# A change to a kernel

A Trainium2 kernel in raw Bass. Each change is traced through the code before it is run; then its result is given, and at the end why.

## The inputs

From the reference program:

~~~python
D_MODEL = 1024
BATCH = 1
SEQ = 256
DEPTH = 2
RNN_WIDTH = D_MODEL // 2
RNN_BLOCKS = 8
RNN_BLOCK = RNN_WIDTH // RNN_BLOCKS
CONV_WIDTH = 4
RGLRU_C = 8.0
ATTN_HEADS = 4
ATTN_HEAD_DIM = 64
ATTN_V_DIM = 2 * ATTN_HEAD_DIM
QK_WIDTH = ATTN_HEADS * 2 * ATTN_HEAD_DIM
ATTN_WIDTH = ATTN_HEADS * ATTN_V_DIM
ROPE_THETA = 10000.0
Q_BLOCK = 128
NEG_INF = -1e30
SSM_WIDTH = D_MODEL // 2
SSM_GROUP = 16
SSM_GROUPS = SSM_WIDTH // SSM_GROUP
SSM_STATE = 64
N_BRANCH = 3
IN_SPLITS = (RNN_WIDTH, 2 * RNN_WIDTH, 2 * RNN_WIDTH + QK_WIDTH, 2 * RNN_WIDTH + 2 * QK_WIDTH, 2 * RNN_WIDTH + 2 * QK_WIDTH + ATTN_WIDTH, 2 * RNN_WIDTH + 2 * QK_WIDTH + ATTN_WIDTH + SSM_WIDTH)
IN_COLS = IN_SPLITS[-1] + N_BRANCH * D_MODEL
N_GROUPS = 4
EXPERTS_PER_GROUP = 8
TOP_K_FINE = 2
EXPERT_FF = D_MODEL // 2
kernel_name = 'hybrid_rglru_diffattn_s5_hmoe'
~~~

The reference program's inputs, by name, type and shape:

~~~text
x: float32 [1, 256, 1024]
positions: int32 [1, 256]
mix_norm_g: float32 [2, 1024]
w_in: float32 [2, 1024, 6144]
conv_w: float32 [2, 4, 512]
conv_b: float32 [2, 512]
rg_wa: float32 [2, 8, 64, 64]
rg_ba: float32 [2, 512]
rg_wx: float32 [2, 8, 64, 64]
rg_bx: float32 [2, 512]
rg_lambda: float32 [2, 512]
lam_q1: float32 [2, 64]
lam_k1: float32 [2, 64]
lam_q2: float32 [2, 64]
lam_k2: float32 [2, 64]
subln_g: float32 [2, 128]
ssm_lambda_re: float32 [2, 32, 64]
ssm_lambda_im: float32 [2, 32, 64]
ssm_b_re: float32 [2, 32, 64, 16]
ssm_b_im: float32 [2, 32, 64, 16]
ssm_c_re: float32 [2, 32, 16, 64]
ssm_c_im: float32 [2, 32, 16, 64]
ssm_d: float32 [2, 32, 16]
ssm_log_dt: float32 [2, 32]
ssm_glu_w: float32 [2, 512, 512]
ssm_glu_b: float32 [2, 512]
proj_rnn: float32 [2, 512, 1024]
proj_attn: float32 [2, 512, 1024]
proj_ssm: float32 [2, 512, 1024]
w_out: float32 [2, 1024, 1024]
ffn_norm_g: float32 [2, 1024]
router_coarse_w: float32 [2, 1024, 4]
router_coarse_b: float32 [2, 4]
router_fine_w: float32 [2, 1024, 32]
router_fine_b: float32 [2, 32]
expert_w1: float32 [2, 4, 8, 1024, 512]
expert_w3: float32 [2, 4, 8, 1024, 512]
expert_w2: float32 [2, 4, 8, 512, 1024]
final_norm_g: float32 [1024]
~~~

## The kernel

This version passes the check below. Parts that the changes do not touch are left out, as marked.

~~~python
from contextlib import ExitStack
import concourse.bass as bass
from concourse import mybir
F32 = mybir.dt.float32
I32 = mybir.dt.int32
ALU = mybir.AluOpType
ACT = mybir.ActivationFunctionType
AX = mybir.AxisListType.X
ds = bass.ds
P = 128
DEPTH = 2
D = 1024
KD = D // P
SEQ = 256
TT = SEQ // P
W = 512
KW = W // P
GATE0 = 6 * W
HEADS = 4
HD = 64
HALF = HD // 2
JT = 16
NS = 64
GI = 16
NEXP = 32
PAIRS = NEXP // 2
SLOTS = 64
FF = 512
MAX_PASSES = SEQ // SLOTS
UNITS = 6
PAIR_UNITS = 12
UNIT = 2048
MIX_UNITS = 36
MIX_FILLS = MIX_UNITS // UNITS
C_ID, C_TRI, C_MASK, C_I64, C_I32, C_FREQ, C_LINIT, C_ONEM = 0, 128, 256, 384, 448, 480, 512, 514
C_COLS = 516
R_DT, R_RE, R_IM, R_MIXG, R_FFNG, R_CW, R_CB, R_BA, R_BX, R_LAM, R_D, R_GLUB, R_SUB = (
    0, 16, 32, 48, 56, 64, 80, 84, 88, 92, 96, 100, 104)
R_ROWS = 105
PROJ_UNIT, GLU_UNIT, OUT_UNIT = (24, 28, 30), 26, 32
PARAM_ROWS = (
    (R_MIXG, "mix_norm_g", 8), (R_RE, "ssm_lambda_re", 16), (R_IM, "ssm_lambda_im", 16), (R_FFNG, "ffn_norm_g", 8),
    (R_CW, "conv_w", 16), (R_CB, "conv_b", 4), (R_BA, "rg_ba", 4), (R_BX, "rg_bx", 4), (R_LAM, "rg_lambda", 4),
    (R_D, "ssm_d", 4), (R_GLUB, "ssm_glu_b", 4), (R_SUB, "subln_g", 1))
N_ROWS = 1 + len(PARAM_ROWS)
N_PARAMS = 32
MAGIC = 12582912.0
INV_2PI = 0.15915494309189535
PI = 3.141592502593994
PI_2A, PI_2B, PI_2C = 6.28125, 0.0019350051879882812, 3.0199159819567e-07
def mixer_units():
    units = []
    for c in (0, 5, 1, 2, 3, 4):
        units += [("in", c * W, kh) for kh in range(2)]
    for c in range(6):
        units += [("in", GATE0 + c * W, kh) for kh in range(2)]
    units += [("proj", 0, h) for h in range(2)]
    units += [("glu", 0, 0), ("glu", 1, 0)]
    units += [("proj", b, h) for b in (1, 2) for h in range(2)]
    units += [("out", h, kh) for h in range(2) for kh in range(2)]
    assert len(units) == MIX_UNITS
    return units
def hybrid_kernel(nc, a, consts, out):
    ctx = ExitStack()
    with ctx:
        def sb(name, shape, dt=F32):
            return ctx.enter_context(nc.sbuf_tensor(name, shape, dt))
        def sem(name):
            return ctx.enter_context(nc.semaphore(name))
# ... lines 70 to 72 left out
        xT = sb("xT", [P, KD, SEQ])
# ... lines 74 to 76 left out
        gates = flat_arena[:, 0:3 * D * TT].rearrange("p (t n) -> p t n", t=TT)
        qkv = flat_arena[:, 6144:6144 + 3 * W * TT].rearrange("p (t n) -> p t n", t=TT)
# ... lines 79 to 83 left out
        kT = sb("kT", [P, HEADS, SEQ])
        work = sb("work", [P, 4, 4 * SEQ])
        tcos = sb("tcos", [P, 4, SEQ])
        tsin = sb("tsin", [P, 4, SEQ])
        bcos = sb("bcos", [P, JT, 32])
        bsin = sb("bsin", [P, JT, 32])
        attn_e = sb("attn_e", [P, 2, SEQ])
        attn_w = sb("attn_w", [P, SEQ])
        attn_wT = sb("attn_wT", [P, 2, P])
        attn_o = sb("attn_o", [P, TT, W])
        raw = sb("raw", [P, P])
        ldt = sb("ldt", [16, 2])
        col = sb("col", [P, P])
# ... lines 97 to 110 left out
        small = sb("small", [P, 160])
# ... lines 112 to 120 left out
        ps = ctx.enter_context(nc.psum_tensor("ps", [P, 8, 512], F32))
        ident = cst[:, C_ID:C_ID + P]
# ... lines 123 to 131 left out
        unit_used = [sem(f"unit_used{i}") for i in range(PAIR_UNITS)]
        rows_ready, params_ready = sem("rows_ready"), sem("params_ready")
        arena_free = sem("arena_free")
        fill_paced = sem("fill_paced")
# ... lines 136 to 139 left out
        layer_sems = []
        def lsem(name):
            s = sem(name)
            layer_sems.append(s)
            return s
# ... lines 145 to 149 left out
        raw_dt = lsem("raw_dt")
        b_turned, b_copied = lsem("b_turned"), lsem("b_copied")
        c_turned, c_copied = lsem("c_turned"), lsem("c_copied")
        ss_ready, var_ready, root_ready = lsem("ss_ready"), lsem("var_ready"), lsem("root_ready")
        xn_ready, xn_turned, xT_ready = lsem("xn_ready"), lsem("xn_turned"), lsem("xT_ready")
        chunk_out = lsem("chunk_out")
        turned, turn_copied = lsem("turned"), lsem("turn_copied")
        fn_asked, fn_served = lsem("fn_asked"), lsem("fn_served")
        sp_ready = lsem("sp_ready")
        conv_ready, rgate_done, rgate_out = lsem("conv_ready"), lsem("rgate_done"), lsem("rgate_out")
        rg_root, gelu_g, yrnn_ready = lsem("rg_root"), lsem("gelu_g"), lsem("yrnn_ready")
        rope_ready = lsem("rope_ready")
        score_done, w_ready = lsem("score_done"), lsem("w_ready")
        prob_in, prob_ready = lsem("prob_in"), lsem("prob_ready")
        wT_done, wT_out, o_done, o_out = lsem("wT_done"), lsem("wT_out"), lsem("o_done"), lsem("o_out")
# ... lines 165 to 184 left out
        units = mixer_units()
        def unit(u):
            v = ring[:, u, :] if u < UNITS else arena[:, u - UNITS, :]
            return v.rearrange("p (k n) -> p k n", n=W)
        def mixer_fill(i, l, p0):
            return l * MIX_FILLS + p0 * PAIRS + i // UNITS
        def pair_fill(u, l, g):
            return (l + 1) * MIX_FILLS + g if u < UNITS else g
        def used_in_mixer(eng, i, l, p0):
            eng.wait_ge(unit_used[i % UNITS], mixer_fill(i, l, p0) + 2)
        def used_in_pair(eng, u, l, g):
            eng.wait_ge(unit_used[u], pair_fill(u, l, g) + 2)
        block = ctx.enter_context(nc.Block())
        @block.sync
        def _(sp):
# ... lines 200 to 206 left out
            def one(ap, l):
                v = ap[ds(l, 1)]
                names = " ".join("bcdef"[:len(v.shape) - 1])
                return v.rearrange(f"a {names} -> (a {names.split()[0]}) {' '.join(names.split()[1:])}")
            sp.dma_start(cst[:, :], consts).then_inc(start_ready, 16)
            sp.dma_start(x[:, :, :], a["x"].rearrange("b (t p) d -> (b p) t d", p=P)).then_inc(start_ready, 16)
            with nc.allow_non_contiguous_dma(reason="one position per partition"):
# ... lines 214 to 216 left out
            with sp.Fori(0, DEPTH) as l:
                p0 = sp.value_load(passes[0:1, 0:1], min_val=0, max_val=MAX_PASSES * DEPTH)
                loads = [0]
                def load(dst, src):
                    loads[0] += 1
                    sp.dma_start(dst, src).then_inc(params_ready, 16)
                def rows(r, name, n):
                    v = a[name][ds(l, 1)]
                    names = "b c d"[:2 * len(v.shape) - 3]
                    sp.dma_start(raw[r:r + n, :], v.rearrange(f"a {names} -> (a {names})").rearrange("(n p) -> n p", p=P))\
                      .then_inc(rows_ready, 16)
                def fill(u, before, src, paced=False):
                    sp.wait_ge(unit_used[u], before + 1)
                    if paced:
                        sp.sem_inc(fill_paced, 1)
                    src = src.rearrange("a p k n -> (a p) k n")
                    sp.dma_start(unit(u)[:, 0:src.shape[1], :], src).then_inc(ring_ready[u], 16)
                def mixer_units_from(first, end):
                    for i in range(first, end):
                        name, b, c = units[i]
                        if name == "in":
                            src = w_in[ds(l, 1), c, :, :, b:b + W]
                        elif name == "proj":
                            src = proj[b][ds(l, 1), :, :, c * W:(c + 1) * W]
                        elif name == "glu":
                            src = glu[ds(l, 1), b]
                        else:
                            src = w_out[ds(l, 1), c, :, :, b * W:(b + 1) * W]
                        fill(i % UNITS, mixer_fill(i, l, p0), src, paced=(i == 0))
                with nc.allow_non_contiguous_dma(reason="small parameters"):
                    sp.dma_start(ldt[:, :], a["ssm_log_dt"][ds(l, 1)].rearrange("a (j h) -> (a j) h", h=2)).then_inc(rows_ready, 16)
                    for row in PARAM_ROWS:
                        rows(*row)
# ... lines 250 to 273 left out
                def fill_pair(p, i):
                    g = p * PAIRS + i
                    u = 0
                    for w in (w1, w3):
                        for kh in range(2):
                            for e in range(2):
                                if u == UNITS:
                                    sp.wait_ge(arena_free, l + 1)
                                fill(u, pair_fill(u, l, g), w[ds(l * NEXP + i * 2 + e, 1), kh])
                                u += 1
                    for h in range(2):
                        for e in range(2):
                            fill(u, pair_fill(u, l, g), w2[ds(l * NEXP + i * 2 + e, 1), :, :, h * W:(h + 1) * W])
                            u += 1
                with sp.Fori(0, PAIRS) as i:
                    fill_pair(p0, i)
                sp.wait_ge(passes_sp, 1)
                sp.sem_clear(passes_sp)
                p1 = sp.value_load(passes[0:1, 0:1], min_val=0, max_val=MAX_PASSES * DEPTH)
                with sp.If(p0 + 1 < p1):
                    with sp.Fori(p0 + 1, p1) as p:
                        with sp.Fori(0, PAIRS) as i:
                            fill_pair(p, i)
            sp.wait_ge(layer_out, DEPTH)
            sp.dma_start(gates[:, 0, 0:D], a["final_norm_g"].to_broadcast([P, D])).then_inc(final_g_ready, 16)
            sp.wait_ge(out_ready, 1)
            sp.dma_start(out.rearrange("b (t p) d -> (b p) t d", p=P), stage[:, :, :]).then_inc(stored, 16)
            sp.wait_ge(stored, 16)
        @block.tensor
        def _(pe):
            for u in range(PAIR_UNITS):
                pe.nop().then_inc(unit_used[u], 1)
            pe.wait_ge(start_ready, 64)
            pe.wait_ge(zeroed, 1)
            with pe.Fori(0, DEPTH) as l:
# ... lines 309 to 312 left out
                pe.wait_ge(raw_dt, 1)
                pe.transpose(ps[:, 6, 0:R_ROWS], raw[0:R_ROWS, :], ident[0:R_ROWS, 0:R_ROWS]).then_inc(param_cols, 1)
                def turn_x():
                    for k in range(KD):
                        for t in range(TT):
                            mm = pe.transpose(ps[:, k // 2, (k % 2) * SEQ + t * P:(k % 2) * SEQ + (t + 1) * P],
                                              stage[:, t, k * P:(k + 1) * P], ident)
                    return mm
                pe.wait_ge(xn_ready, 1)
                turn_x().then_inc(xn_turned, 1)
                def turn_bc():
                    pe.wait_ge(params_ready, (l + 1) * (16 * N_PARAMS))
                    for n in range(2):
                        for k in range(KW):
                            v = bnat[:, n, 4 * k:4 * k + 4, :].rearrange("p j c -> p (j c)")
                            mm = pe.transpose(ps[:, 4 + n, k * P:(k + 1) * P], v, ident)
                    mm.then_inc(b_turned, 1)
                    pe.wait_ge(col_copied, 1)
                    for n in range(2):
                        for k in range(KW):
                            mm = pe.transpose(ps[:, 6 + n, k * P:(k + 1) * P], cdup[:, n, k, :], ident)
                    mm.then_inc(c_turned, 1)
                def unit_ready(i):
                    pe.wait_ge(ring_ready[i % UNITS], (mixer_fill(i, l, p0) + 1) * 16)
                def in_part(c, kh, t):
                    i = 2 * c + kh
                    if t == 0:
                        if kh == 0 and c >= 2:
                            pe.wait_ge(chunk_out, c - 1)
                        unit_ready(i)
                    for k in range(4):
                        kk = 4 * kh + k
                        mm = pe.matmul(ps[:, 2 * (c % 2) + t, :], xT[:, kk, t * P:(t + 1) * P], unit(i % UNITS)[:, k, :],
                                       start=(kk == 0), stop=(kk == KD - 1))
                    if t == TT - 1:
                        mm.then_inc(unit_used[i % UNITS], 1)
                def in_half(c, kh):
                    for t in range(TT):
                        in_part(c, kh, t)
                def turn_chunk(n, src, wait_chunk):
                    pe.wait_ge(wait_chunk[0], wait_chunk[1])
                    if n >= 1:
                        pe.wait_ge(turn_copied, n)
                    for k in range(KW):
                        for t in range(TT):
                            mm = pe.transpose(ps[:, 6 + k // 2, (k % 2) * SEQ + t * P:(k % 2) * SEQ + (t + 1) * P],
                                              src(t, k), ident)
                    mm.then_inc(turned, 1)
                def staged(c):
                    return lambda t, k: stage[:, t, (c % 2) * W + k * P:(c % 2) * W + (k + 1) * P]
                def rgate(n, wt):
                    if n == 0:
                        pe.wait_ge(conv_ready, 1)
                        pe.wait_ge(turn_copied, 2)
                    else:
                        pe.wait_ge(rgate_out, 1)
                    for k in range(KW):
                        mm = pe.matmul(ps[:, 6 + k // 2, (k % 2) * SEQ:(k % 2 + 1) * SEQ], wt[:, k, :],
                                       work[:, 0, k * SEQ:(k + 1) * SEQ], start=True, stop=True)
                    mm.then_inc(rgate_done, 1)
                def scores(n):
                    h, t = divmod(n, TT)
                    if n == 0:
                        pe.wait_ge(turn_copied, 5)
                    else:
                        pe.wait_ge(wT_out, n)
                        pe.wait_ge(o_out, n)
                    for c in range(2):
                        mm = pe.matmul(ps[:, 6 + c, 0:(t + 1) * P], qT[64 * c:64 * c + 64, h, t * P:(t + 1) * P],
                                       kT[64 * c:64 * c + 64, h, 0:(t + 1) * P], start=True, stop=True)
                    mm.then_inc(score_done, 1)
                def turn_w(n):
                    h, t = divmod(n, TT)
                    pe.wait_ge(w_ready, n + 1)
                    for k in range(t + 1):
                        mm = pe.transpose(ps[:, 6, k * P:(k + 1) * P], attn_w[:, k * P:(k + 1) * P], ident)
                    mm.then_inc(wT_done, 1)
                def attend(n):
                    h, t = divmod(n, TT)
                    pe.wait_ge(wT_out, n + 1)
                    for k in range(t + 1):
                        mm = pe.matmul(ps[:, 7, 0:P], attn_wT[:, k, :], qkv[:, k, 2 * W + h * P:2 * W + (h + 1) * P],
                                       start=(k == 0), stop=(k == t))
                    mm.then_inc(o_done, 1)
                def bu(m):
                    if m == 0:
                        pe.wait_ge(b_copied, 1)
                        pe.wait_ge(turn_copied, 2)
                    else:
                        pe.wait_ge(bu_read, m)
                    if m >= 2:
                        pe.wait_ge(y_read, m // 2)
                    for j in (2 * m, 2 * m + 1):
                        k, q = divmod(j, 4)
                        for n in range(2):
                            mm = pe.matmul(ps[:, 4 + j % 2, n * SEQ:(n + 1) * SEQ], bmat[32 * q:32 * q + 32, n, k, :],
                                           uT[32 * q:32 * q + 32, k, :], start=True, stop=True)
                    mm.then_inc(bu_done, 1)
                def cy(k):
                    pe.wait_ge(s_ready, k + 1)
                    for q in range(4):
                        j = 4 * k + q
                        for n, (cm, w) in enumerate(((0, 0), (1, 1), (2, 2), (2, 3))):
                            mm = pe.matmul(ps[32 * q:32 * q + 32, 4, 0:SEQ], ccoef[:, cm, j, :],
                                           work[:, w, q * SEQ:(q + 1) * SEQ], start=(n == 0), stop=(n == 3))
                    mm.then_inc(y_done, 1)
                def project(b, yT, halves):
                    for h in halves:
                        i = PROJ_UNIT[b] + h
                        n = 2 * b + h
                        if n == 0:
                            pe.wait_ge(chunk_out, 12)
                        if n >= 2:
                            pe.wait_ge(proj_read, n - 1)
                        unit_ready(i)
                        wt = unit(i % UNITS)
                        for t in range(TT):
                            for k in range(KW):
                                mm = pe.matmul(ps[:, 2 * (n % 2) + t, :], yT[:, k, t * P:(t + 1) * P], wt[:, k, :],
                                               start=(k == 0), stop=(k == KW - 1))
                        mm.then_inc(unit_used[i % UNITS], 1)
                pe.wait_ge(xT_ready, 1)
                in_half(0, 0)
# ... lines 436 to 454 left out
                bu(1)
                in_half(5, 1)
                in_half(6, 0)
                cy(0)
                in_half(6, 1)
                turn_chunk(3, lambda t, k: qkv[:, t, k * P:(k + 1) * P], (rope_ready, 1))
                bu(2)
                in_half(7, 0)
                turn_chunk(4, lambda t, k: qkv[:, t, W + k * P:W + (k + 1) * P], (rope_ready, 1))
                bu(3)
                in_half(7, 1)
                scores(0)
                in_part(8, 0, 0)
                cy(1)
                parts = [(c, kh, t) for c in range(8, 12) for kh in range(2) for t in range(TT)]
                between = {0: lambda: bu(4), 1: lambda: bu(5), 3: lambda: cy(2), 4: lambda: bu(6), 5: lambda: bu(7)}
                for n in range(2 * HEADS):
                    turn_w(n)
                    if n in between:
                        between[n]()
                    attend(n)
                    in_part(*parts[2 * n + 1])
                    if n + 1 < 2 * HEADS:
                        scores(n + 1)
                        in_part(*parts[2 * n + 2])
                cy(3)
                pe.wait_ge(yrnn_ready, 1)
                project(0, grT, (0, 1))
                pe.wait_ge(z_out, 1)
                unit_ready(GLU_UNIT)
                unit_ready(GLU_UNIT + 1)
                for m in range(KW):
                    for k in range(KW):
# ... lines 488 to 490 left out
                        if m == KW - 1 and k % 2 == 1:
                            mm.then_inc(unit_used[u], 1)
                pe.wait_ge(o_normed, 1)
                for h in range(HEADS):
# ... lines 495 to 505 left out
                for h in range(2):
                    for kh in range(2):
# ... lines 508 to 510 left out
                        for t in range(TT):
                            for k in range(4):
                                kk = 4 * kh + k
                                mm = pe.matmul(ps[:, 2 * h + t, :], xT[:, kk, t * P:(t + 1) * P], wt[:, k, :],
                                               start=(kk == 0), stop=(kk == KD - 1))
                        mm.then_inc(unit_used[i % UNITS], 1)
                pe.wait_ge(xn_ready, 2)
                turn_x().then_inc(xn_turned, 1)
# ... lines 519 to 535 left out
                def gather(ready):
                    pe.wait_ge(onehot_ready, ready)
                    pe.wait_ge(xe_out, ready)
                    for k in range(KD):
                        for t in range(TT):
                            mm = pe.matmul(ps[:, 4 + k // 4, (k % 4) * P:(k % 4 + 1) * P], stage[:, t, k * P:(k + 1) * P],
                                           onehot[:, t, :], start=(t == 0), stop=(t == TT - 1))
                    mm.then_inc(gather_done, 1)
                def scatter(g):
                    for n in range(2 * TT):
                        h, t = divmod(n, TT)
                        pe.wait_ge(scat_read, g * (2 * TT) + n + 1)
                        pe.matmul(ps[:, 7 - n % 2, :], pgT[:, t * P:(t + 1) * P], ye[:, h * W:(h + 1) * W],
                                  start=True, stop=True).then_inc(scat_done, 1)
# ... lines 550 to 598 left out
        def _(act):
# ... lines 600 to 607 left out
            with act.Fori(0, DEPTH) as l:
# ... lines 609 to 613 left out
                def after(ins):
                    steps[0] += 1
                    ins.then_inc(act_step, 1)
                    act.wait_ge(act_step, steps[0])
                def squares():
                    for t in range(TT):
                        after(act.activation(work[:, 3, :], x[:, t, :], ACT.Square, accum_out=small[:, t:t + 1]))
                    act.nop().then_inc(ss_ready, 1)
                def root(n, v, m):
                    act.wait_ge(var_ready, m)
                    act.activation(v, v, ACT.Sqrt).then_inc(root_ready, 1)
                def turn_out(n, g0):
                    act.wait_ge(xn_turned, n)
                    for k in range(KD):
                        ins = act.activation(xT[:, k, :], ps[:, k // 2, (k % 2) * SEQ:(k % 2 + 1) * SEQ], ACT.Copy,
                                             scale=col[:, g0 + k:g0 + k + 1])
                        after(ins)
                    act.nop().then_inc(xT_ready, 1)
# ... lines 632 to 638 left out
                def serve(m, v, f):
                    act.wait_ge(fn_asked, m + 1)
                    act.activation(v, v, f).then_inc(fn_served, 1)
                serve(0, small[:, 20:40], ACT.Tanh)
                serve(1, s5[:, 0, :], ACT.Tanh)
                serve(2, s5[:, 3:5, :], ACT.Sin)
                def chunk(c):
                    used_in_mixer(act, 2 * c + 1, l, p0)
                    if c < 3:
                        if c >= 2:
                            act.wait_ge(turned, c - 1)
                        dst = stage[:, :, (c % 2) * W:(c % 2 + 1) * W]
                    elif c < 6:
                        dst = qkv[:, :, (c - 3) * W:(c - 2) * W]
                    else:
                        dst = gates[:, :, (c - 6) * W:(c - 5) * W]
                    act.activation(dst, ps[:, 2 * (c % 2):2 * (c % 2) + 2, :], ACT.Copy if c < 6 else ACT.Sigmoid)\
                       .then_inc(chunk_out, 1)
                def turn_copy(n, dst):
                    act.wait_ge(turned, n + 1)
                    act.activation(dst, ps[:, 6:8, :].rearrange("p b (k s) -> p (b k) s", s=SEQ), ACT.Copy)\
                       .then_inc(turn_copied, 1)
# ... lines 661 to 692 left out
                chunk(4)
                chunk(5)
                chunk(6)
                turn_copy(3, qT[:, :, :])
                turn_copy(4, kT[:, :, :])
                chunk(7)
                for n in range(2 * HEADS):
                    h, t = divmod(n, TT)
                    act.wait_ge(prob_in, n + 1)
                    for c in range(2):
                        after(act.activation(attn_e[:, c, 0:(t + 1) * P], attn_e[:, c, 0:(t + 1) * P], ACT.Exp,
                                             bias=small[:, 52 + c:53 + c], scale=HD ** -0.5, accum_out=small[:, 54 + c:55 + c]))
                    act.nop().then_inc(prob_ready, 1)
                    act.wait_ge(wT_done, n + 1)
                    act.activation(attn_wT[:, 0:t + 1, :], ps[:, 6, 0:(t + 1) * P].rearrange("p (k s) -> p k s", s=P), ACT.Copy)\
                       .then_inc(wT_out, 1)
                    act.wait_ge(o_done, n + 1)
                    act.activation(attn_o[:, t, h * P:(h + 1) * P], ps[:, 7, 0:P], ACT.Copy).then_inc(o_out, 1)
                    if n % 2 == 1:
                        chunk(8 + n // 2)
                act.wait_ge(z_in, 1)
                act.activation(zT[:, :, :], zT[:, :, :], ACT.Gelu_apprx_tanh).then_inc(z_out, 1)
                root(1, small[:, 64:72], 2)
                used_in_mixer(act, GLU_UNIT + 1, l, p0)
                for m in range(KW):
                    after(act.activation(work[:, 0, m * SEQ:(m + 1) * SEQ], ps[:, 4 + m // 2, (m % 2) * SEQ:(m % 2 + 1) * SEQ],
# ... lines 719 to 721 left out
                act.activation(qT[:, :, :], ps[:, 6:8, :].rearrange("p b (k s) -> p (b k) s", s=SEQ), ACT.Copy,
                               scale=small[:, 84:85]).then_inc(oT_out, 1)
                act.wait_ge(m_turned, 1)
                for b in range(4):
# ... lines 726 to 731 left out
                act.wait_ge(fn_asked, 5)
                act.activation(ro[:, 1, :, 0:4], ro[:, 1, :, 0:4], ACT.Exp).then_inc(fn_served, 1)
                act.wait_ge(fn_asked, 6)
                act.activation(small[:, 80:82], small[:, 80:82], ACT.Exp).then_inc(fn_served, 1)
                act.wait_ge(passes_act, 1)
                act.sem_clear(passes_act)
                p1 = act.value_load(passes[0:1, 0:1], min_val=0, max_val=MAX_PASSES * DEPTH)
                def gathered(n):
                    act.wait_ge(gather_done, n)
                    for k in range(KD):
                        ins = act.activation(xe[:, k, :], ps[:, 4 + k // 4, (k % 4) * P:(k % 4 + 1) * P], ACT.Copy,
                                             scale=col[:, R_FFNG + k:R_FFNG + k + 1])
                    ins.then_inc(xe_out, 1)
                gathered((l + 1) + p0 * PAIRS)
                with act.Fori(p0, p1) as p:
                    with act.Fori(0, PAIRS) as i:
# ... lines 748 to 750 left out
                        act.wait_ge(hT_done, g + 1)
                        act.activation(hT[:, :, :], ps[:, 6, :].rearrange("p (f s) -> p f s", f=4), ACT.Copy).then_inc(hT_out, 1)
                        act.wait_ge(pgT_done, g + 1)
                        act.activation(pgT, ps[:, 7, 0:SEQ], ACT.Copy).then_inc(pgT_out, 1)
                        gathered(g + (l + 2))
                        used_in_pair(act, 11, l, g)
                        act.activation(ye.rearrange("p (h n) -> p h n", h=2), ps[:, 2:4, :], ACT.Copy).then_inc(ye_out, 1)
            act.wait_ge(final_in, 1)
            for t in range(TT):
                act.activation(work[:, 3, :], x[:, t, :], ACT.Square, accum_out=small[:, t:t + 1]).then_inc(final_out, 1)
                act.wait_ge(final_out, t + 1)
            act.wait_ge(final_in, 2)
            act.activation(small[:, 2:4], small[:, 2:4], ACT.Sqrt).then_inc(final_out, 1)
        @block.vector
        def _(dve):
            steps = [0]
            def after(ins):
                steps[0] += 1
                ins.then_inc(dve_step, 1)
                dve.wait_ge(dve_step, steps[0])
            def tt(o, i0, i1, op):
                after(dve.tensor_tensor(o, i0, i1, op))
            def tsc(o, i0, s1, s2, op0, op1=None):
                after(dve.tensor_scalar(o, i0, s1, s2, op0, op1) if op1 is not None
                      else dve.tensor_scalar(o, i0, s1, None, op0))
            def stt(o, i0, s, i1, op0, op1):
                after(dve.scalar_tensor_tensor(o, i0, s, i1, op0, op1))
            MUL, ADD, SUB, MAX, MIN, EQ = ALU.mult, ALU.add, ALU.subtract, ALU.max, ALU.min, ALU.is_equal
            def reduce_angle(th, kk, c):
                tsc(kk, th, INV_2PI, MAGIC, MUL, ADD)
                tsc(kk, kk, MAGIC, None, SUB)
                for part in (PI_2A, PI_2B, PI_2C):
                    stt(th, kk, -part, th, MUL, ADD)
                tsc(th, th, -PI, PI, MAX, MIN)
                stt(c, th, -1.0, th, MUL, MAX)
                tsc(c, c, -1.0, PI / 2, MUL, ADD)
# ... lines 787 to 806 left out
            with dve.Fori(0, DEPTH) as l:
# ... lines 808 to 819 left out
                def normed(n):
                    dve.wait_ge(ss_ready, n)
                    tsc(small[:, 2:4], small[:, 0:2], 1.0 / D, 1e-6, MUL, ADD)
                    dve.nop().then_inc(var_ready, 1)
                    return small[:, 2:4]
                def scaled(m):
                    dve.wait_ge(root_ready, m)
                    after(dve.reciprocal(small[:, 4:6], small[:, 2:4]))
                    for t in range(TT):
                        tsc(stage[:, t, :], x[:, t, :], small[:, 4 + t:5 + t], None, MUL)
                    dve.nop().then_inc(xn_ready, 1)
# ... lines 831 to 923 left out
                def double(tc, tsn, n, power, t0, t1, j0, nj):
                    er = pre[:, j0:j0 + nj, power, 0].unsqueeze(2).to_broadcast([P, nj, n])
                    ei = pre[:, j0:j0 + nj, power, 1].unsqueeze(2).to_broadcast([P, nj, n])
                    c, s = tc[:, :, 0:n], tsn[:, :, 0:n]
                    tt(t0, c, er, MUL)
                    tt(t1, s, ei, MUL)
                    tt(tc[:, :, n:2 * n], t0, t1, SUB)
                    tt(t0, c, ei, MUL)
                    tt(t1, s, er, MUL)
                    tt(tsn[:, :, n:2 * n], t0, t1, ADD)
# ... lines 934 to 939 left out
                def tables(k, tmp):
                    after(dve.tensor_copy(tcos[:, :, 0:32], bcos[:, 4 * k:4 * k + 4, :]))
                    after(dve.tensor_copy(tsin[:, :, 0:32], bsin[:, 4 * k:4 * k + 4, :]))
                    for n in (5, 6, 7):
                        t0, t1 = (tmp[:, r * 512:r * 512 + (4 << n)].rearrange("p (j n) -> p j n", j=4) for r in range(2))
                        double(tcos[:, :, :], tsin[:, :, :], 1 << n, n, t0, t1, 4 * k, 4)
                def turn_in(m):
                    q = 2 * (m % 2)
                    dve.wait_ge(bu_done, m + 1)
                    pr, pi = ps[:, 4:6, 0:SEQ], ps[:, 4:6, SEQ:2 * SEQ]
                    c, s = tcos[:, q:q + 2, :], tsin[:, q:q + 2, :]
                    w = [work[:, n, q * SEQ:(q + 2) * SEQ].rearrange("p (j s) -> p j s", j=2) for n in range(4)]
                    tt(w[0], pr, c, MUL)
                    tt(w[1], pi, s, MUL)
                    tt(w[2], pi, c, MUL)
                    tt(w[3], pr, s, MUL)
                    dve.nop().then_inc(bu_read, 1)
                def scans(k, n):
                    for q in range(4):
                        r = slice(q * SEQ, (q + 1) * SEQ)
                        m = MAG[:, 4 * k + q:4 * k + q + 1].to_broadcast([P, SEQ])
                        after(dve.tensor_tensor_scan(work[:, n + 1, r], m, work[:, n, r], 0.0, MUL, ADD))
                def recur_re(k):
                    tt(work[:, 0, :], work[:, 0, :], work[:, 1, :], ADD)
                    tt(work[:, 2, :], work[:, 2, :], work[:, 3, :], SUB)
                    scans(k, 0)
                def recur_im(k):
                    scans(k, 2)
                    c, s = (v[:, :, :].rearrange("p j s -> p (j s)") for v in (tcos, tsin))
                    tt(work[:, 0, :], work[:, 1, :], c, MUL)
                    tt(work[:, 2, :], work[:, 1, :], s, MUL)
                    tt(work[:, 1, :], work[:, 3, :], s, MUL)
                    tt(work[:, 3, :], work[:, 3, :], c, MUL)
                    dve.nop().then_inc(s_ready, 1)
                def y_out(k):
                    dve.wait_ge(y_done, k + 1)
                    stt(zT[:, k, :], uT[:, k, :], col[:, R_D + k:R_D + k + 1], ps[:, 4, 0:SEQ], MUL, ADD)
                    dve.nop().then_inc(y_read, 1)
# ... lines 978 to 980 left out
                def kws(v):
                    return v.rearrange("p (k s) -> p k s", k=KW)
# ... lines 983 to 994 left out
                    r = slice(k * SEQ, (k + 1) * SEQ)
                    after(dve.tensor_tensor_scan(xrT[:, k, 3:], work[:, 1, r], work[:, 3, r], 0.0, MUL, ADD))
                mask = cst[:, C_MASK:C_MASK + P]
                def masked(n):
                    t = n % TT
                    dve.wait_ge(score_done, n + 1)
                    sc = ps[:, 6:8, 0:SEQ]
                    if t == 1:
                        after(dve.tensor_copy(attn_e[:, :, 0:P], sc[:, :, 0:P]))
                    tt(attn_e[:, :, t * P:(t + 1) * P], sc[:, :, t * P:(t + 1) * P],
                       mask.unsqueeze(1).to_broadcast([P, 2, P]), ADD)
                    after(dve.tensor_reduce(small[:, 52:54], attn_e[:, :, 0:(t + 1) * P], AX, MAX))
                    tsc(small[:, 52:54], small[:, 52:54], -HD ** -0.5, None, MUL)
                    dve.nop().then_inc(prob_in, 1)
                def weights(n):
                    t = n % TT
                    dve.wait_ge(prob_ready, n + 1)
                    after(dve.reciprocal(small[:, 56:58], small[:, 54:56]))
                    tt(small[:, 57:58], small[:, 57:58], small[:, 88:89], MUL)
                    if n >= 1:
                        dve.wait_ge(wT_done, n)
                    w = attn_w[:, 0:(t + 1) * P]
                    tsc(w, attn_e[:, 0, 0:(t + 1) * P], small[:, 56:57], None, MUL)
                    stt(w, attn_e[:, 1, 0:(t + 1) * P], small[:, 57:58], w, MUL, ADD)
                    dve.nop().then_inc(w_ready, 1)
                turn_in(0)
                turn_in(1)
                recur_re(0)
                recur_im(0)
                dve.wait_ge(chunk_out, 5)
                dve.wait_ge(turned, 3)
                flat = stage[:, 0, :], stage[:, 1, :]
# ... lines 1027 to 1042 left out
                turn_in(3)
                recur_re(1)
                recur_im(1)
                dve.wait_ge(fn_served, 4)
                tt(small[:, 88:89], small[:, 87:88], small[:, 86:87], SUB)
                tt(small[:, 88:89], small[:, 88:89], cst[:, ds(l + C_LINIT, 1)], SUB)
                masked(0)
                tables(2, tmp)
                y_out(1)
                weights(0)
                masked(1)
                turn_in(4)
                weights(1)
                masked(2)
                turn_in(5)
                recur_re(2)
                weights(2)
                masked(3)
                recur_im(2)
                weights(3)
                masked(4)
                tables(3, tmp)
                y_out(2)
                weights(4)
                masked(5)
                turn_in(6)
                weights(5)
                masked(6)
                turn_in(7)
                recur_re(3)
                weights(6)
                masked(7)
                recur_im(3)
                weights(7)
                y_out(3)
                dve.nop().then_inc(z_in, 1)
                dve.wait_ge(o_out, 2 * HEADS)
                o8 = attn_o[:, :, :].rearrange("p t (h v) -> p (t h) v", v=P)
                sq = work[:, 1, :].rearrange("p (g v) -> p g v", v=P)
                tt(sq, o8, o8, MUL)
# ... lines 1083 to 1089 left out
                def gated(n):
                    b, h = divmod(n, 2)
                    used_in_mixer(dve, PROJ_UNIT[b] + h, l, p0)
                    bank = 2 * (n % 2)
                    gt = gates[:, :, b * D + h * W:b * D + (h + 1) * W]
                    mg = stage[:, :, h * W:(h + 1) * W]
                    tt(mg if b == 0 else gt, ps[:, bank:bank + 2, :], gt, MUL)
                    if b:
                        tt(mg, mg, gt, ADD)
                    dve.nop().then_inc(proj_read, 1)
# ... lines 1100 to 1121 left out
                def first_of_max(oh, v, n, io):
                    after(dve.tensor_reduce(m2, v, AX, MAX))
                    tt(oh, v, m2.unsqueeze(2).to_broadcast([P, TT, n]), EQ)
                    stt(oh, oh, -64.0, io, MUL, ADD)
                    after(dve.tensor_reduce(m3, oh, AX, MIN))
                    tsc(m3, m3, 64.0, None, ADD)
                    tt(oh, io, m3.unsqueeze(2).to_broadcast([P, TT, n]), EQ)
# ... lines 1129 to 1183 left out
                def one_hots(e0):
                    for e in range(2):
                        for t in range(TT):
                            ins = dve.tensor_scalar(onehot[:, t, e * SLOTS:(e + 1) * SLOTS], io64,
                                                    rank[:, t, ds(e0 + e, 1)], None, EQ)
                    return ins
                def weigh(e0):
                    for e in range(2):
                        for t in range(TT):
                            ins = dve.tensor_scalar(weighted[:, t, e * SLOTS:(e + 1) * SLOTS], io64,
                                                    rank[:, t, ds(e0 + e, 1)], gate[:, t, ds(e0 + e, 1)], EQ, MUL)
                    return ins
# ... lines 1196 to 1252 left out
def kernel(**inputs):
# ... lines 1254 to 1259 left out
    for name, v in inputs.items():
# ... lines 1261 to 1264 left out
        aps[name] = nc.dram_tensor("in_" + name, v.shape, _mybir.dt.from_np(v.dtype), kind="ExternalInput").ap()
    arrays["consts"] = constants()
    consts = nc.dram_tensor("consts", (P, C_COLS), F32, kind="ExternalInput").ap()
    out = nc.dram_tensor("result", (1, SEQ, D), F32, kind="ExternalOutput").ap()
# ... lines 1269 to 1271 left out
~~~

## The check

Each version is built for the chip and then run in the instruction-level simulator with its race detector on. The run must end, and the outputs must be finite and agree with the reference within bounds. A version can fail by a data race, a semaphore race, a deadlock, NaN or inf, wrong values, a read of memory that it has not written, or a refusal by the build. The simulator fills memory that was never written with NaN and refuses most reads of bytes that still belong to an earlier tile.

## Change 1, to the kernel above

~~~diff
--- before.py
+++ after.py
@@ -37,6 +37,7 @@
 R_DT, R_RE, R_IM, R_MIXG, R_FFNG, R_CW, R_CB, R_BA, R_BX, R_LAM, R_D, R_GLUB, R_SUB = (
     0, 16, 32, 48, 56, 64, 80, 84, 88, 92, 96, 100, 104)
 R_ROWS = 105
+LATE = 8
 PROJ_UNIT, GLU_UNIT, OUT_UNIT = (24, 28, 30), 26, 32
 PARAM_ROWS = (
     (R_MIXG, "mix_norm_g", 8), (R_RE, "ssm_lambda_re", 16), (R_IM, "ssm_lambda_im", 16), (R_FFNG, "ffn_norm_g", 8),
@@ -44,6 +45,7 @@
     (R_D, "ssm_d", 4), (R_GLUB, "ssm_glu_b", 4), (R_SUB, "subln_g", 1))
 N_ROWS = 1 + len(PARAM_ROWS)
 N_PARAMS = 32
+A_SMALL = 52, 136
 MAGIC = 12582912.0
 INV_2PI = 0.15915494309189535
 PI = 3.141592502593994
@@ -87,7 +89,7 @@
         tsin = sb("tsin", [P, 4, SEQ])
         bcos = sb("bcos", [P, JT, 32])
         bsin = sb("bsin", [P, JT, 32])
-        attn_e = sb("attn_e", [P, 2, SEQ])
+        attn_e = sb("attn_e", [P, 2, 2, SEQ])
         attn_w = sb("attn_w", [P, SEQ])
         attn_wT = sb("attn_wT", [P, 2, P])
         attn_o = sb("attn_o", [P, TT, W])
@@ -153,6 +155,7 @@
         ss_ready, var_ready, root_ready = lsem("ss_ready"), lsem("var_ready"), lsem("root_ready")
         xn_ready, xn_turned, xT_ready = lsem("xn_ready"), lsem("xn_turned"), lsem("xT_ready")
         chunk_out = lsem("chunk_out")
+        late_done, late_out = lsem("late_done"), lsem("late_out")
         turned, turn_copied = lsem("turned"), lsem("turn_copied")
         fn_asked, fn_served = lsem("fn_asked"), lsem("fn_served")
         sp_ready = lsem("sp_ready")
@@ -279,6 +282,7 @@
                             for e in range(2):
                                 if u == UNITS:
                                     sp.wait_ge(arena_free, l + 1)
+                                    sp.sem_inc(fill_paced, 1)
                                 fill(u, pair_fill(u, l, g), w[ds(l * NEXP + i * 2 + e, 1), kh])
                                 u += 1
                     for h in range(2):
@@ -349,6 +353,24 @@
                 def in_half(c, kh):
                     for t in range(TT):
                         in_part(c, kh, t)
+                def late_part(q):
+                    j, kh = divmod(q, 2)
+                    c, t = LATE + j // TT, j % TT
+                    i = 2 * c + kh
+                    if kh == 0:
+                        if j < 2:
+                            pe.wait_ge(chunk_out, LATE - 1)
+                        else:
+                            pe.wait_ge(late_out, j - 1)
+                    unit_ready(i)
+                    for k in range(4):
+                        kk = 4 * kh + k
+                        mm = pe.matmul(ps[:, j % 2, :], xT[:, kk, t * P:(t + 1) * P], unit(i % UNITS)[:, k, :],
+                                       start=(kk == 0), stop=(kk == KD - 1))
+                    if t == TT - 1:
+                        mm.then_inc(unit_used[i % UNITS], 1)
+                    elif kh == 1:
+                        mm.then_inc(late_done, 1)
                 def turn_chunk(n, src, wait_chunk):
                     pe.wait_ge(wait_chunk[0], wait_chunk[1])
                     if n >= 1:
@@ -375,23 +397,26 @@
                     if n == 0:
                         pe.wait_ge(turn_copied, 5)
                     else:
-                        pe.wait_ge(wT_out, n)
-                        pe.wait_ge(o_out, n)
+                        pe.wait_ge(prob_in, n)
                     for c in range(2):
                         mm = pe.matmul(ps[:, 6 + c, 0:(t + 1) * P], qT[64 * c:64 * c + 64, h, t * P:(t + 1) * P],
                                        kT[64 * c:64 * c + 64, h, 0:(t + 1) * P], start=True, stop=True)
                     mm.then_inc(score_done, 1)
                 def turn_w(n):
                     h, t = divmod(n, TT)
+                    if n == 0:
+                        pe.wait_ge(chunk_out, LATE)
                     pe.wait_ge(w_ready, n + 1)
                     for k in range(t + 1):
-                        mm = pe.transpose(ps[:, 6, k * P:(k + 1) * P], attn_w[:, k * P:(k + 1) * P], ident)
+                        mm = pe.transpose(ps[:, 2, k * P:(k + 1) * P], attn_w[:, k * P:(k + 1) * P], ident)
                     mm.then_inc(wT_done, 1)
                 def attend(n):
                     h, t = divmod(n, TT)
                     pe.wait_ge(wT_out, n + 1)
+                    if n >= 1:
+                        pe.wait_ge(o_out, n)
                     for k in range(t + 1):
-                        mm = pe.matmul(ps[:, 7, 0:P], attn_wT[:, k, :], qkv[:, k, 2 * W + h * P:2 * W + (h + 1) * P],
+                        mm = pe.matmul(ps[:, 3, 0:P], attn_wT[:, k, :], qkv[:, k, 2 * W + h * P:2 * W + (h + 1) * P],
                                        start=(k == 0), stop=(k == t))
                     mm.then_inc(o_done, 1)
                 def bu(m):
@@ -421,7 +446,9 @@
                         i = PROJ_UNIT[b] + h
                         n = 2 * b + h
                         if n == 0:
-                            pe.wait_ge(chunk_out, 12)
+                            pe.wait_ge(late_out, 2 * HEADS)
+                        if n == 1:
+                            pe.wait_ge(o_out, 2 * HEADS)
                         if n >= 2:
                             pe.wait_ge(proj_read, n - 1)
                         unit_ready(i)
@@ -458,25 +485,26 @@
                 cy(0)
                 in_half(6, 1)
                 turn_chunk(3, lambda t, k: qkv[:, t, k * P:(k + 1) * P], (rope_ready, 1))
-                bu(2)
                 in_half(7, 0)
                 turn_chunk(4, lambda t, k: qkv[:, t, W + k * P:W + (k + 1) * P], (rope_ready, 1))
+                bu(2)
+                in_part(7, 1, 0)
                 bu(3)
-                in_half(7, 1)
+                in_part(7, 1, 1)
                 scores(0)
-                in_part(8, 0, 0)
+                late_part(0)
                 cy(1)
-                parts = [(c, kh, t) for c in range(8, 12) for kh in range(2) for t in range(TT)]
                 between = {0: lambda: bu(4), 1: lambda: bu(5), 3: lambda: cy(2), 4: lambda: bu(6), 5: lambda: bu(7)}
                 for n in range(2 * HEADS):
+                    if n + 1 < 2 * HEADS:
+                        scores(n + 1)
+                    late_part(2 * n + 1)
                     turn_w(n)
                     if n in between:
                         between[n]()
+                    if n + 1 < 2 * HEADS:
+                        late_part(2 * n + 2)
                     attend(n)
-                    in_part(*parts[2 * n + 1])
-                    if n + 1 < 2 * HEADS:
-                        scores(n + 1)
-                        in_part(*parts[2 * n + 2])
                 cy(3)
                 pe.wait_ge(yrnn_ready, 1)
                 project(0, grT, (0, 1))
@@ -696,20 +724,34 @@
                 turn_copy(3, qT[:, :, :])
                 turn_copy(4, kT[:, :, :])
                 chunk(7)
+                def exponentials(n):
+                    t = n % TT
+                    act.wait_ge(prob_in, n + 1)
+                    e, r = attn_e[:, n % 2], A_SMALL[n % 2]
+                    for c in range(2):
+                        ins = act.activation(e[:, c, 0:(t + 1) * P], e[:, c, 0:(t + 1) * P], ACT.Exp,
+                                             bias=small[:, r + c:r + c + 1], scale=HD ** -0.5,
+                                             accum_out=small[:, r + 2 + c:r + 3 + c])
+                        after(ins)
+                    act.nop().then_inc(prob_ready, 1)
+                def late_chunk(j):
+                    c, t = LATE + j // TT, j % TT
+                    if t == 0:
+                        act.wait_ge(late_done, j // TT + 1)
+                    else:
+                        used_in_mixer(act, 2 * c + 1, l, p0)
+                    act.activation(gates[:, t, (c - 6) * W:(c - 5) * W], ps[:, j % 2, :], ACT.Sigmoid).then_inc(late_out, 1)
+                exponentials(0)
                 for n in range(2 * HEADS):
                     h, t = divmod(n, TT)
-                    act.wait_ge(prob_in, n + 1)
-                    for c in range(2):
-                        after(act.activation(attn_e[:, c, 0:(t + 1) * P], attn_e[:, c, 0:(t + 1) * P], ACT.Exp,
-                                             bias=small[:, 52 + c:53 + c], scale=HD ** -0.5, accum_out=small[:, 54 + c:55 + c]))
-                    act.nop().then_inc(prob_ready, 1)
+                    if n + 1 < 2 * HEADS:
+                        exponentials(n + 1)
                     act.wait_ge(wT_done, n + 1)
-                    act.activation(attn_wT[:, 0:t + 1, :], ps[:, 6, 0:(t + 1) * P].rearrange("p (k s) -> p k s", s=P), ACT.Copy)\
-                       .then_inc(wT_out, 1)
+                    act.activation(attn_wT[:, 0:t + 1, :], ps[:, 2, 0:(t + 1) * P].rearrange("p (k s) -> p k s", s=P),
+                                   ACT.Copy).then_inc(wT_out, 1)
+                    late_chunk(n)
                     act.wait_ge(o_done, n + 1)
-                    act.activation(attn_o[:, t, h * P:(h + 1) * P], ps[:, 7, 0:P], ACT.Copy).then_inc(o_out, 1)
-                    if n % 2 == 1:
-                        chunk(8 + n // 2)
+                    act.activation(attn_o[:, t, h * P:(h + 1) * P], ps[:, 3, 0:P], ACT.Copy).then_inc(o_out, 1)
                 act.wait_ge(z_in, 1)
                 act.activation(zT[:, :, :], zT[:, :, :], ACT.Gelu_apprx_tanh).then_inc(z_out, 1)
                 root(1, small[:, 64:72], 2)
@@ -998,24 +1040,25 @@
                 def masked(n):
                     t = n % TT
                     dve.wait_ge(score_done, n + 1)
-                    sc = ps[:, 6:8, 0:SEQ]
+                    sc, e, r = ps[:, 6:8, 0:SEQ], attn_e[:, n % 2], A_SMALL[n % 2]
                     if t == 1:
-                        after(dve.tensor_copy(attn_e[:, :, 0:P], sc[:, :, 0:P]))
-                    tt(attn_e[:, :, t * P:(t + 1) * P], sc[:, :, t * P:(t + 1) * P],
+                        after(dve.tensor_copy(e[:, :, 0:P], sc[:, :, 0:P]))
+                    tt(e[:, :, t * P:(t + 1) * P], sc[:, :, t * P:(t + 1) * P],
                        mask.unsqueeze(1).to_broadcast([P, 2, P]), ADD)
-                    after(dve.tensor_reduce(small[:, 52:54], attn_e[:, :, 0:(t + 1) * P], AX, MAX))
-                    tsc(small[:, 52:54], small[:, 52:54], -HD ** -0.5, None, MUL)
+                    after(dve.tensor_reduce(small[:, r:r + 2], e[:, :, 0:(t + 1) * P], AX, MAX))
+                    tsc(small[:, r:r + 2], small[:, r:r + 2], -HD ** -0.5, None, MUL)
                     dve.nop().then_inc(prob_in, 1)
                 def weights(n):
                     t = n % TT
+                    e, r = attn_e[:, n % 2], A_SMALL[n % 2]
                     dve.wait_ge(prob_ready, n + 1)
-                    after(dve.reciprocal(small[:, 56:58], small[:, 54:56]))
-                    tt(small[:, 57:58], small[:, 57:58], small[:, 88:89], MUL)
+                    after(dve.reciprocal(small[:, r + 4:r + 6], small[:, r + 2:r + 4]))
+                    tt(small[:, r + 5:r + 6], small[:, r + 5:r + 6], small[:, 88:89], MUL)
                     if n >= 1:
                         dve.wait_ge(wT_done, n)
                     w = attn_w[:, 0:(t + 1) * P]
-                    tsc(w, attn_e[:, 0, 0:(t + 1) * P], small[:, 56:57], None, MUL)
-                    stt(w, attn_e[:, 1, 0:(t + 1) * P], small[:, 57:58], w, MUL, ADD)
+                    tsc(w, e[:, 0, 0:(t + 1) * P], small[:, r + 4:r + 5], None, MUL)
+                    stt(w, e[:, 1, 0:(t + 1) * P], small[:, r + 5:r + 6], w, MUL, ADD)
                     dve.nop().then_inc(w_ready, 1)
                 turn_in(0)
                 turn_in(1)
@@ -1046,34 +1089,15 @@
                 dve.wait_ge(fn_served, 4)
                 tt(small[:, 88:89], small[:, 87:88], small[:, 86:87], SUB)
                 tt(small[:, 88:89], small[:, 88:89], cst[:, ds(l + C_LINIT, 1)], SUB)
+                s5_steps = (
+                    lambda: (tables(2, tmp), y_out(1)), lambda: turn_in(4), lambda: (turn_in(5), recur_re(2)), lambda: recur_im(2),
+                    lambda: (tables(3, tmp), y_out(2)), lambda: turn_in(6), lambda: (turn_in(7), recur_re(3)), lambda: recur_im(3))
                 masked(0)
-                tables(2, tmp)
-                y_out(1)
-                weights(0)
-                masked(1)
-                turn_in(4)
-                weights(1)
-                masked(2)
-                turn_in(5)
-                recur_re(2)
-                weights(2)
-                masked(3)
-                recur_im(2)
-                weights(3)
-                masked(4)
-                tables(3, tmp)
-                y_out(2)
-                weights(4)
-                masked(5)
-                turn_in(6)
-                weights(5)
-                masked(6)
-                turn_in(7)
-                recur_re(3)
-                weights(6)
-                masked(7)
-                recur_im(3)
-                weights(7)
+                for n in range(2 * HEADS):
+                    if n + 1 < 2 * HEADS:
+                        masked(n + 1)
+                    s5_steps[n]()
+                    weights(n)
                 y_out(3)
                 dve.nop().then_inc(z_in, 1)
                 dve.wait_ge(o_out, 2 * HEADS)
~~~

### Trace

1. Hunks in order.
 - Constants `LATE = 8` and `A_SMALL = 52, 136`.
 - `attn_e` becomes [P, 2, 2, SEQ].
 - New layer semaphores `late_done` and `late_out`.
 - SP: one extra `sp.sem_inc(fill_paced, 1)` at u == UNITS.
 - PE: `late_part(q)` on banks 0/1. `scores` waits on `prob_in`. `turn_w` moves to bank 2 and `attend` to bank 3. `project` waits on `late_out` and `o_out`. `bu(2)`, `in_part(7,1,*)` and the attention loop are reordered.
 - ACT: `exponentials` and `late_chunk(j)`; the wT and o copies read banks 2 and 3.
 - DVE: `masked` and `weights` use a parity buffer; `s5_steps` interleaves with them.

2. Space and views. `attn_e` grows from 2048 to 4096 bytes per partition. The whole allocation is partly left out, so no total can be formed. `attn_e[:, n % 2]` gives [P, 2, SEQ], and `e[:, :, t*P:(t+1)*P]` is [P, 2, 128], which matches the broadcast mask. Columns 136..141 lie inside the 160 of `small`. The printed uses are 0:6, 20:40, 52:58, 64:72, 80:82, 84 and 86:89, with no overlap. Other slices of `small` may stand in left-out lines.

3. `fill_paced`. In `fill_pair`, u == 6 is met once per pair, so the semaphore rises once more per pair. No printed line waits on it. Its waiters, if any, are in left-out lines; the printed lines show no wait that these increments could meet wrongly.

4. `late_part` trips.
 - q=0: j=0, c=8, t=0, kh=0, i=16, bank 0. Bank 0 last held chunk 6, and `pe.wait_ge(chunk_out, 7)` covers chunks 0..6.
 - q=1: kh=1, i=17, stop, `late_done` = 1.
 - q=2: j=1, t=1, bank 1, same `chunk_out` wait; unit 16 is released here, and unit 17 at q=3.
 - q=8: j=4, c=10, i=20, bank 0, waits `late_out` >= 3, which is `late_chunk(2)`, the last reader of bank 0.
 - q=15: j=7, c=11, i=23, bank 1.
 Is any unit released before t=0 has used it? No: both parts at t=0 precede the parts at t=1, and `unit_used` rises only under `t == TT - 1`. Each unit rises exactly once, so SP's fill counts keep their values. Units 22 and 23 refill slots 4 and 5 after q=2 and q=3; nothing earlier in PE order needs them.

5. ACT side of that. For j=0, 2, 4, 6 the waits are `late_done` 1, 2, 3, 4, and PE makes four increments. For odd j, `used_in_mixer(act, 2*c+1)` waits on the release attached to the final matmul. Matmuls complete in program order, so the whole group has landed. The eight writes cover t=0 and t=1 of columns 1024 to 3071 of `gates`, the same cells as chunks 8..11 before.

6. Do groups clear each other's written-bits? As the Trainium skill's PSUM page says, a first matmul clears its whole bank over the quadrants it touches. Between `late_part(2n+2)` and `late_part(2n+3)` PE runs `attend` (bank 3) and `scores` (6, 7); `turn_w` uses 2, and `bu` and `cy` use 4 and 5. None touches bank 0 or 1. The chunk 7 groups in banks 2 and 3 stay open across `turn_chunk(4)`, `bu(2)` and `bu(3)`, which use 4 to 7. They stop before `turn_w(0)`.

7. Banks 2 and 3. At n=0 `turn_w` waits `chunk_out` 8, so chunk 7 has been read. At n=1, bank 2's copy is covered by `attend(0)`, which waited `wT_out` 1. `attend(1)` waits `o_out` 1 for bank 3. At n=7 the same holds with 7. ACT can read bank 3 while PE writes bank 2, and bank 0 while PE writes bank 1: different banks, so no collision.

8. Banks 6 and 7. `scores(n)` for n >= 1 waits `prob_in` n, sent after `masked(n-1)` waited for each of its own steps. `scores(0)` waits `turn_copied` 5. Removed waits: `wT_out` and `o_out` in `scores` guarded banks 6/7 against readers that have now left them.

9. `attn_e` and `small` parity. `masked(2)` rewrites buffer 0 after `weights(0)`, which waited `prob_ready` 1 and finished through `after`. So `exponentials(0)` is finished with it. `exponentials(1)` uses buffer 1 and columns 136..139 while `weights(0)` uses 54..57 and 88. `attn_w` keeps its `wT_done` wait. `attn_wT` is rewritten at n+1 after ACT waited `o_done` n+1.

10. Can the four queues lock? Middle trip n=3.
 - PE: `scores(4)` needs `masked(3)`, issued in DVE trip 2. `late_part(7)` needs its unit. `turn_w(3)` needs `weights(3)`.
 - DVE trip 3: `masked(4)` needs `scores(4)`, already issued. `recur_im(2)` waits on no other engine. `weights(3)` needs `exponentials(3)`, run in ACT trip 2 before its `wT_done` wait.
 - PE then runs `cy(2)` with `s_ready` 3, and `late_part(8)` with `late_out` 3, from ACT trip 2.
 - ACT trip 3: `exponentials(4)` needs `masked(4)`, then `wT_done` 4, then `late_chunk(3)` needs q=7, issued before `turn_w(3)`.
 - `attend(3)` follows. No cycle.
 First trip: `y_out(1)` needs `cy(1)`, ahead of the loop. `bu(4)` needs `y_read` 2, reached before `weights(0)`. Later, `turn_in(5)` in trip 2 needs `bu(5)` from PE trip 1; `y_out(2)` in trip 4 needs `cy(2)` from trip 3; `turn_in(6)` in trip 5 needs `bu(6)` from trip 4; `turn_in(7)` in trip 6 needs `bu(7)` from trip 5. Last trip: no next scores, and `late_part(15)` has a free bank by `late_out` 6, taken at q=14.

11. Moved `bu(2)`. It now follows `turn_chunk(4)`, which needs `rope_ready` and `turn_copied` 4. `turn_chunk(3)` already needed the rope before the old `bu(2)`. `turn_copy(3)` follows chunks 4 to 6, none of which needs `bu(2)` in the printed lines. The DVE lines around `turn_in(2)` are left out. The `bu_read` and `y_read` waits inside `bu` remain.

12. S5 data. The order tables(2), y_out(1), turn_in 4, 5, recur 2, tables(3), y_out(2), turn_in 6, 7, recur 3 is the old order. `work` is rewritten by `turn_in(4)` and `turn_in(6)` only after `y_out` has waited for PE's reads.

13. `project`. n=0 (banks 0, 1) waits `late_out` 8; n=1 (2, 3) waits `o_out` 8. The bank 2 read was already awaited in `attend(7)`. `gated` reads `gates` after project's release, which follows `late_out` 8. The remaining printed `chunk_out` waits ask for at most 8, and chunks 0..7 supply exactly 8.

14. Weighing. No printed line yields a fault. The riskiest new access is the early `scores(n+1)` write to banks 6/7 while attention n is unfinished; `pe.wait_ge(prob_in, n)` closes it. Residual risk sits in hidden slices of `small` at 136..141, hidden users of `fill_paced` and the hidden space total. The forecast is a pass.

Verdict before the run: it passes the check (chance of passing: 80 in 100).

### Result

The version passed the check.

## Why change 1 passed

A near version failed with a data race:

~~~text
PsumBankConflict: PSUM bank conflict (core 0): Activation READ(ps) and the earlier PE WRITE(ps) both use PSUM bank 7, partitions 0-31, and nothing orders them: the earlier instruction is PE instruction #281 and engine Activation is only synchronized with PE instructions through #279.
Prior Instruction I-977 :  PE Matmult out=[dt.float32@ps_set+3584:[[4096, 128], [1, 128]]] in=[dt.float32@kT_set+65792:[[1024, 64], [1, 128]], dt.float32@qT_set+65792:[[1024, 64], [1, 128]]] start_tensor_calc=True stop_tensor_calc=True tile_size=(64, 128) tile_position=(64, 0)  update:S[score_done]++1
[cut]
~~~

From that version to this one (the hunks that bear on the fault; 5 others are left out):

~~~diff
--- before.py
+++ after.py
@@ -385,7 +405,9 @@
                 def turn_w(n):
                     h, t = divmod(n, TT)
+                    if n == 0:
+                        pe.wait_ge(chunk_out, LATE)
                     pe.wait_ge(w_ready, n + 1)
                     for k in range(t + 1):
-                        mm = pe.transpose(ps[:, 6, SEQ + k * P:SEQ + (k + 1) * P], attn_w[:, k * P:(k + 1) * P], ident)
+                        mm = pe.transpose(ps[:, 2, k * P:(k + 1) * P], attn_w[:, k * P:(k + 1) * P], ident)
                     mm.then_inc(wT_done, 1)
                 def attend(n):
@@ -395,5 +417,5 @@
                         pe.wait_ge(o_out, n)
                     for k in range(t + 1):
-                        mm = pe.matmul(ps[:, 7, SEQ:SEQ + P], attn_wT[:, k, :], qkv[:, k, 2 * W + h * P:2 * W + (h + 1) * P],
+                        mm = pe.matmul(ps[:, 3, 0:P], attn_wT[:, k, :], qkv[:, k, 2 * W + h * P:2 * W + (h + 1) * P],
                                        start=(k == 0), stop=(k == t))
                     mm.then_inc(o_done, 1)
@@ -425,5 +447,7 @@
                         n = 2 * b + h
                         if n == 0:
-                            pe.wait_ge(chunk_out, 12)
+                            pe.wait_ge(late_out, 2 * HEADS)
+                        if n == 1:
+                            pe.wait_ge(o_out, 2 * HEADS)
                         if n >= 2:
                             pe.wait_ge(proj_read, n - 1)
@@ -718,10 +748,9 @@
                         exponentials(n + 1)
                     act.wait_ge(wT_done, n + 1)
-                    act.activation(attn_wT[:, 0:t + 1, :], ps[:, 6, SEQ:SEQ + (t + 1) * P].rearrange("p (k s) -> p k s", s=P),
+                    act.activation(attn_wT[:, 0:t + 1, :], ps[:, 2, 0:(t + 1) * P].rearrange("p (k s) -> p k s", s=P),
                                    ACT.Copy).then_inc(wT_out, 1)
+                    late_chunk(n)
                     act.wait_ge(o_done, n + 1)
-                    act.activation(attn_o[:, t, h * P:(h + 1) * P], ps[:, 7, SEQ:SEQ + P], ACT.Copy).then_inc(o_out, 1)
-                    if n % 2 == 1:
-                        chunk(8 + n // 2)
+                    act.activation(attn_o[:, t, h * P:(h + 1) * P], ps[:, 3, 0:P], ACT.Copy).then_inc(o_out, 1)
                 act.wait_ge(z_in, 1)
                 act.activation(zT[:, :, :], zT[:, :, :], ACT.Gelu_apprx_tanh).then_inc(z_out, 1)
~~~

The easiest place to break is the score prefetch. In the old kernel `scores(n)` waited for `wT_out` and `o_out`, so ACT had emptied banks 6 and 7 before PE wrote scores there. Now it waits only `pe.wait_ge(prob_in, n)`, which proves that DVE has read the last scores and does not show that ACT has made its latest copies.

That is enough because ACT's attention copies have left those banks: `turn_w` writes `ps[:, 2, ...]`, `attend` writes `ps[:, 3, 0:P]`, and both copies read there.

The near version kept the attention output in `ps[:, 7, SEQ:SEQ + P]`. Its message names an ACT read against a PE score matmul into bank 7 (offset 3584 is 7 × 512) that updates `score_done`. The likely pair is the `attn_o` copy of an even n against `scores(n + 2)`, which PE issues straight after `attend(n)`. With n even, `attend(n)` is one matmul and `scores(n + 2)` two, which fits ACT being synchronized through #279 while #281 is the second score matmul. The other columns did not help: the message counts bank and partitions, and the PSUM page says a different address in the same bank and quadrant still collides. Bank 6 was covered there, since `attend(n)` waits `wT_out`.

In the new banks, `pe.wait_ge(o_out, n)` in `attend` and `pe.wait_ge(o_out, 2 * HEADS)` in `project` guard bank 3.

On a chip. No chip run of this version is shown, and a pass in the simulator leaves that open.

The trace in hindsight. The forecast was right. Step 8 decided it: the removed waits guarded banks 6 and 7 "against readers that have now left them", which is what the near version's run bears out. Step 7 closes the new homes in banks 2 and 3. One clause of step 6 is loose: `in_part(7, 1, 0)` stops the bank 2 group before `bu(3)`, so only the bank 3 group stays open across `bu(3)`; its conclusion stands, since `bu` does not touch either bank. The closing ranking credits `prob_in` alone for banks 6 and 7; that wait needs step 8's bank move beside it. The pass settles, for the simulator, the doubts left on hidden slices of `small`, hidden users of `fill_paced`, the space total and the moved `bu(2)`; steps 2, 3 and 11 rested on left-out lines there.

To carry over. When a prefetch replaces its waits on one reader of a PSUM bank with a wait on another, list every other engine that still reads or writes any column of that bank in the same quadrants, and check that each is either awaited or moved to another bank or quadrant.
